# A change to a kernel

A Trainium2 kernel in raw Bass. Each change is traced through the code before it is run; then its result is given, and at the end why.

## The inputs

From the reference program:

~~~python
D_MODEL = 1024
BATCH = 1
SEQ = 1024
DEPTH = 2
DEC_BATCH = 1
DEC_SEQ = 64
PAST_LEN = 512
CHUNK = 64
HEAD_DIM = 64
N_EVEN = (DEPTH + 1) // 2
N_ODD = DEPTH // 2
EPS = 1e-6
ROPE_THETA = 10000.0
A_HEADS = 8
A_KV_HEADS = 2
IDX_HEADS = 8
IDX_DIM = 64
IDX_W_SCALE = (IDX_HEADS * IDX_DIM) ** -0.5
TOPK_MAX = 256
QBLOCK = 128
B_HEADS = 8
B_LEFT_CHUNKS = 8
B_WINDOW = B_LEFT_CHUNKS * CHUNK
B_MAX_REL = 128
C_HEADS = 16
C_KV_HEADS = 2
C_WINDOW = 128
C_LEFT_CHUNKS = C_WINDOW // CHUNK
D_FF = -(-8 * D_MODEL // (3 * 256)) * 256
EVEN_SIZES = (A_HEADS * HEAD_DIM, A_KV_HEADS * HEAD_DIM, A_KV_HEADS * HEAD_DIM,
              IDX_HEADS * IDX_DIM, IDX_DIM, IDX_HEADS,
              B_HEADS * HEAD_DIM, B_HEADS * HEAD_DIM, B_HEADS * HEAD_DIM)
EVEN_IN = (A_HEADS + 2 * A_KV_HEADS + 3 * B_HEADS) * HEAD_DIM + (IDX_HEADS + 1) * IDX_DIM + IDX_HEADS
EVEN_OUT = (A_HEADS + B_HEADS) * HEAD_DIM
ODD_IN = (C_HEADS + 2 * C_KV_HEADS) * HEAD_DIM
~~~

The reference program's inputs, by name, type and shape:

~~~text
x_prompt: float32 [1, 1024, 1024]
x_sample: float32 [1, 64, 1024]
cache_a_k: float32 [1, 1, 512, 2, 64]
cache_a_v: float32 [1, 1, 512, 2, 64]
cache_a_kidx: float32 [1, 1, 512, 64]
cache_b_k: float32 [1, 1, 512, 8, 64]
cache_b_v: float32 [1, 1, 512, 8, 64]
cache_c_k: float32 [1, 1, 128, 2, 64]
cache_c_v: float32 [1, 1, 128, 2, 64]
norm_mix: float32 [2, 1024]
norm_ffn: float32 [2, 1024]
w_in_even: float32 [1, 1024, 2888]
w_out_even: float32 [1, 1024, 1024]
a_q_norm: float32 [1, 64]
a_k_norm: float32 [1, 64]
idx_k_norm: float32 [1, 64]
b_q_norm: float32 [1, 64]
b_k_norm: float32 [1, 64]
b_rel_bias: float32 [1, 8, 257]
w_in_odd: float32 [1, 1024, 1280]
w_out_odd: float32 [1, 1024, 1024]
c_q_norm: float32 [1, 64]
c_k_norm: float32 [1, 64]
c_sinks: float32 [1, 16]
w_ffn_in: float32 [2, 1024, 5632]
w_ffn_out: float32 [2, 2816, 1024]
~~~

## The kernel

This version passes the check below. Parts that the changes do not touch are left out, as marked.

~~~python
from contextlib import ExitStack
import concourse.bass as bass
import numpy as np
from concourse import mybir
F32 = mybir.dt.float32
F32R = mybir.dt.float32r
BF16 = mybir.dt.bfloat16
I32 = mybir.dt.int32
ALU = mybir.AluOpType
ACT = mybir.ActivationFunctionType
AX = mybir.AxisListType
P = 128
D = 1024
KT = D // P
CHUNK = 64
HD = 64
SAMPLE, PROMPT, PAST = 64, 1024, 512
NTOK = SAMPLE + PROMPT
TILES = 1 + PROMPT // P
# ... lines 20 to 23 left out
TOPK_P, TOPK_S = 256, 144
MASKED = -1e30
SW = 512
IDX_SCALE = 512 ** -0.5
EVEN_GROUPS = [("ikv", 328, 3, 3), ("iq", 512, 0, 8), ("aq", 512, 8, 8),
               ("bq", 512, 8, 0), ("bk", 512, 8, 0), ("bv", 512, 0, 0)]
ODD_GROUPS = [("ckv", 256, 2, 2), ("cq0", 512, 8, 8), ("cq1", 512, 8, 8)]
def tile_cols(t):
    return (0, P) if t == 0 else (SAMPLE + P * (t - 1), SAMPLE + P * t)
def cuts_for(col_end):
    return 1 + max(i for i, (c0, _) in enumerate(CUTS) if c0 < col_end)
TOPK_TILES = [0] + list(range(3, TILES))
def score_width(t):
    return PAST + SAMPLE if t == 0 else P * t
PIECES = []
# ... lines 39 to 46 stand in the diff
_o = 0
for _t in TOPK_TILES:
    SCORE_OFF[_t] = _o
# ... lines 50 to 76 stand in the diff
        self.heads = 16 if kind == "C" else 8
        self.group = 4 if kind == "C" else 2
        self.steps = self.heads // self.group
        self.og_steps = 2 if kind == "C" else 4
        if kind == "A":
            self.blocks = list(range(8, 13)) if t == 0 else list(range(t))
        elif kind == "B":
            self.blocks = list(range(8, 13)) if t == 0 else list(range(max(0, t - 5), t))
        else:
            self.blocks = [8, 9] if t == 0 else list(range(max(0, t - 2), t))
        self.width = P * len(self.blocks) - (P - SAMPLE if t == 0 else 0)
# ... lines 88 to 93 left out
class Plan:
# ... lines 95 to 98 left out
        self.first = [sum(x.steps for x in jobs[:j]) for j in range(len(jobs) + 1)]
# ... lines 100 to 125 left out
    def bank_uses(self, j, what):
# ... lines 127 to 129 left out
        return [(what, j, i) for i in range(2 if job.kind == "C" else 1)]
    def last_step(self, g):
        j, i = self.groups[g]
        return self.first[j] + (i + 1) * self.jobs[j].og_steps - 1
    def groups_of(self, j):
        return sum(1 for x in self.groups if x[0] <= j)
    def probs_moved(self, n, x):
        return self.pt_base[n] + 1 + max(k for k, g in enumerate(self.pt_groups[n]) if any(u[0] == x for u in g))
    def count(self, kinds, use):
        return sum(1 for u in self.uses[:self.use_no[use] + 1] if u[0] in kinds)
# ... lines 140 to 156 stand in the diff
            done += 1
        out.append(done)
    return out
def spread_over_steps(done):
    free, start = [], {}
    for s, (j, i) in enumerate(EVEN_PLAN.steps):
        job = EVEN_PLAN.jobs[j]
        if job.kind == "A" and i == 0:
            start[job.t] = s
        free.append(max(680 * len(job.blocks), 2500) - 2.2 * job.width - 500)
    last = min(start[t] for t in TOPK_GROUPS[-1]) - 1
    todo = sum(item_cost(k) for k in range(done, len(ITEMS)))
    ratio, credit, out = todo / sum(free[:last]), 0, []
# ... lines 170 to 176 stand in the diff
    return out
UNIT_SHARE = 0.90
ITEMS_BY_UNIT = spread_over_units()
ITEMS_BY_STEP = spread_over_steps(ITEMS_BY_UNIT[-1])
def band_block(b):
    return (b - 8 if b >= 8 else 5 + b) % 6
def build(nc, a):
    ctx = ExitStack()
    with ctx:
# ... lines 186 to 191 left out
            def cut(self, name, shape, dt=F32):
                size = (int(np.prod(shape[1:])) * 4 + 31) // 32 * 32
                for s in self.spans:
                    if s[1] - s[0] >= size:
                        t = nc.alloc_sbuf_tensor_at(name, shape, dt, offset=s[0])
                        s[0] += size
                        return t
                raise ValueError(f"no room for {name}: {size} in {self.spans}")
        whole = Region((base, top))
# ... lines 201 to 217 left out
        neg_max = whole.cut("neg_max", [P, 6, 4])
        row_sum = whole.cut("row_sum", [P, 2, 16])
        row_inv = whole.cut("row_inv", [P, 8])
        raw_max = whole.cut("raw_max", [P, 6, 4])
        sink_e = whole.cut("sink_e", [P, 2, 16])
        cut_var = whole.cut("cut_var", [P, 3])
        cut_rstd = whole.cut("cut_rstd", [P, 3])
        tok_var = whole.cut("tok_var", [P, TILES])
        tok_rstd = whole.cut("tok_rstd", [P, TILES])
# ... lines 227 to 234 stand in the diff
        raw_at = whole.spans[0][0]
        raw = whole.cut("raw", [P, 4, SW])
        ring_hi_at = whole.spans[0][0]
        ring_hi = whole.cut("ring_hi", [P, RING, SW], F32R)
        ring_lo_at = whole.spans[0][0]
        ring_lo = whole.cut("ring_lo", [P, RING, SW], F32R)
        rest_at = whole.spans[0][0]
        xt_at = (top - KT * NTOK * 4) // 64 * 64
        xT = nc.alloc_sbuf_tensor_at("xT", [P, KT, NTOK], F32, offset=xt_at)
# ... lines 244 to 267 left out
        pr = Region((rest_at, xt_at))
        p_sq = pr.cut("p_sq", [P, 512])
        p_yn = pr.cut("p_yn", [P, 2, 512])
        p_rot = pr.cut("p_rot", [P, 512])
        p_out = pr.cut("p_out", [P, 3, 512])
# ... lines 273 to 278 stand in the diff
        hi_4, hi_8, hi_16 = [ring_hi_at + x * slot for x in (4, 8, 16)]
        lo_4, lo_8 = [ring_lo_at + x * slot for x in (4, 8)]
        idx_at = rest_at + 7 * 512 * 4
        count_flags, mask_flags, mask_cum = [], [], []
        for n, (at, at_2) in enumerate(((rest_at + 2048, rest_at + 6144), (raw_at, raw_at + 4096))):
            count_flags.append(nc.alloc_sbuf_tensor_at(f"count_flags{n}", [P, 2, 1024], BF16, offset=at))
            mask_cum.append(nc.alloc_sbuf_tensor_at(f"mask_cum{n}", [P, 1024], F32, offset=at))
            mask_flags.append(nc.alloc_sbuf_tensor_at(f"mask_flags{n}", [P, 1024], BF16, offset=at_2))
# ... lines 287 to 299 left out
        bias = [(behind_all if h < 7 else stream).cut(f"bias{h}", [P, 640]) for h in range(8)]
# ... lines 301 to 312 left out
        def bank(i):
            return s_banks[i // 2][:, 512 * (i % 2):512 * (i % 2) + 512] if i < 4 else banks[i - 4][:, :]
        def sem(name):
            return ctx.enter_context(nc.semaphore(name))
# ... lines 317 to 324 left out
        hi_done = sem("hi_done")
        lo_done = sem("lo_done")
# ... lines 327 to 349 left out
        ixt_mm = sem("ixt_mm")
        ixt_out = sem("ixt_out")
        piece_mm = sem("piece_mm")
        piece_relu = sem("piece_relu")
        piece_w = sem("piece_w")
# ... lines 355 to 360 stand in the diff
        silu_made = sem("silu_made")
        h_made = sem("h_made")
        h_hi_made = sem("h_hi_made")
        h_lo_made = sem("h_lo_made")
        dn_mm = sem("dn_mm")
# ... lines 366 to 400 left out
        EVEN0, OUT0, ODD0, OUT1 = 0, 6, 8, 11
        half_of = [0, 1, 0, 1, 0, 1, 0, 1, 0, 1, 0, 1, 0]
        half_of[OUT1], half_of[OUT1 + 1] = 0, 1
        FFN_SLICES = FGROUPS * 12
        first_slice = [8 * g + (FFN_SLICES if g >= ODD0 else 0) for g in range(len(groups))]
# ... lines 406 to 408 left out
        def wait_group(eng, g):
            if g < OUT0:
                eng.wait_ge(unit_mm, TILES * (g + 1))
            elif ODD0 <= g < OUT1:
                eng.wait_ge(unit_mm, TILES * (OUT0 + g - ODD0 + 1))
            else:
                layer = int(g >= OUT1)
                eng.wait_ge(out_mm, 24 * layer + (24 if g in (OUT0, OUT1) else 20))
        def group_free(eng, g):
            before = [x for x in range(g) if half_of[x] == half_of[g]]
            if before:
                wait_group(eng, before[-1])
# ... lines 421 to 429 left out
        def load_slice(eng, i, src, width):
            if i >= 4:
                eng.wait_ge(lo_done, i - 3)
            eng.dma_start(raw[:, i % 4, 0:width], src).then_inc(raw_in[i % 4], 16)
        def split_hi(eng, i, sl, width):
            eng.wait_ge(raw_in[i % 4], 16 * (i // 4 + 1))
            eng.activation(ring_hi[:, sl, 0:width], raw[:, i % 4, 0:width], ACT.Copy).then_inc(hi_done, 1)
        def split_lo(eng, i, sl, width):
            eng.wait_ge(hi_done, i + 1)
            eng.tensor_tensor(ring_lo[:, sl, 0:width], raw[:, i % 4, 0:width],
                              ring_hi[:, sl, 0:width].bitcast(F32), ALU.subtract).then_inc(lo_done, 1)
        def group_slices(fn, eng, g, ks):
            for k in ks:
                src, width = groups[g][k]
# ... lines 444 to 454 left out
        def stores(layer, u):
# ... lines 456 to 459 left out
            if name == "ikv":
                out.append((scr["akv"][t], (64, 320), slice(0, P)))
                pre, at = ("s", slice(0, 64)) if t == 0 else ("p", slice(r0, r0 + P))
# ... lines 463 to 465 left out
            elif name in ("aq", "bq", "bk", "bv"):
                out.append((scr[name][t], (0, 512), slice(0, P)))
                if name in ("bk", "bv") and (t == 0 or t >= 5):
                    at = slice(0, 64) if t == 0 else slice(r0 - 512, r0 - 512 + P)
# ... lines 470 to 537 left out
        def load_job(eng, layer, j):
# ... lines 539 to 543 left out
            if job.kind == "B" and job.t >= 2:
                done = job_of(plan.jobs, "B", job.t - 2)
# ... lines 546 to 548 left out
        def load_ffn(eng, layer):
            w1, w2 = a["w_up"][layer], a["w_down"][layer]
            first = ffn_slice[layer]
# ... lines 552 to 569 left out
        def _(sp):
# ... lines 571 to 592 left out
            wait_group(sp, OUT0 - 1)
# ... lines 594 to 598 left out
            for h in range(8):
                sp.dma_start(bias[h][:], a["bias"][:, h, :]).then_inc(bias_in, 16)
            for j in range(2, len(EVEN_JOBS)):
                load_job(sp, 0, j)
            sp.wait_ge(topk_step, len(ITEMS))
# ... lines 604 to 644 left out
        def pe_norm_spread(pe, n, c):
            pe.wait_ge(diag_made, 3 * (n // 2) + c + 1)
            pe.matmul(bank(5 + c)[:, 0:384], ones[:], n_diag[:], start=True, stop=True).then_inc(rstd_spread, 1)
# ... lines 648 to 653 left out
        def pe_index_transpose(pe, u):
# ... lines 655 to 666 left out
            else:
                for i in range(4):
                    mm = pe.transpose(bank(3)[:, P * i:P * i + P], p_out[:, v % 3, P * i:P * i + P], ident[:])
            mm.then_inc(ixt_mm, 1)
        def ixt_no(v):
            return sum(1 for x in range(v) if UNITS[0][x][0] == 0 or UNITS[0][x][1] in TOPK_TILES)
        def ik_pair(v):
            return p_out[:, v % 3, 384:512]
        def pe_piece(pe, i):
            t, h, c, w, _ = PIECES[i]
            if i == 0:
# ... lines 678 to 688 stand in the diff
                width = (EVEN_GROUPS, ODD_GROUPS)[layer][g][1]
                c0, c1 = tile_cols(t)
                uu = UBASE[layer] + u
                if uu >= 3:
                    pe.wait_ge(unit_read, uu - 2)
                if layer and u < 3:
                    pe.wait_ge(dn_add, 24 * FGROUPS - 3 + u)
                out = bank(uu % 3)[:, 0:width]
                for k in range(KT):
                    if g == 0:
                        wait_xn(pe, n_norm, 8 * (cuts_for(c1) - 1) + k)
                    if t == 0:
                        pe.wait_ge(lo_done, first_slice[g0 + g] + k + 1)
# ... lines 702 to 758 left out
        def pe_attention(pe, layer):
            plan, s, b_ = plans[layer], asem[layer], (eb, cb)[layer]
            n_steps = len(plan.steps)
            def transposes(use):
                what, j, i = use
                job, n = plan.jobs[j], plan.use_no[use]
                if n:
                    before = plan.uses[n - 1]
                    if before[0] == "o":
                        pe.wait_ge(s.o_scaled, plan.count("o", before))
                    else:
                        pe.wait_ge(s.qk_out, plan.count("qk", before))
                if what == "o":
                    pe.wait_ge(s.inv_wide, plan.count("o", use))
# ... lines 773 to 849 left out
        def pe_out_project(pe, layer, g0, n_norm):
            plan, s = plans[layer], asem[layer]
            pe.wait_ge(s.o_lo, len(plan.groups))
            for v in range(24):
# ... lines 854 to 857 left out
                for k in range(KT):
                    if v in (0, 4):
                        pe.wait_ge(lo_done, first_slice[g0 + m // 4] + k + 1)
                    sl, col = 8 * half_of[g0 + m // 4] + k, P * (m % 4)
# ... lines 862 to 870 left out
        def pe_ffn(pe, layer, n_norm):
            first = ffn_slice[layer]
            ub, db = 6 * FGROUPS * layer, 24 * FGROUPS * layer
            def up(par, n, i, peeled):
                for f in range(2):
                    for c, (c0, w) in enumerate(CUTS):
# ... lines 877 to 881 left out
                        for part in range(2):
                            out = bank(2 * (q % 2) + part)[:, 0:w]
                            for k in range(KT):
                                if peeled and f == 0 and part == 0:
                                    wait_xn(pe, n_norm, 8 * c + k)
                                if q == 0 and part == 0:
                                    pe.wait_ge(lo_done, i + (k + 1))
                                col, sl = 256 * part + P * f, 8 * peeled + k
# ... lines 890 to 896 left out
            def down(par, n, i, d, last):
                pe.wait_ge(h_lo_made, n)
                for v in range(24):
# ... lines 900 to 903 left out
                    for f in range(2):
                        if m in (0, 4) and c == 0:
                            pe.wait_ge(lo_done, i + (2 * f + m // 4 + 1))
                        sl = 8 + 2 * f + m // 4
                        col = P * (m % 4)
# ... lines 909 to 928 left out
        TOK_MADE = 4
        def norm_square(eng, n, q):
# ... lines 931 to 936 left out
            if n == 0:
                eng.tensor_tensor(n_sq[:, q % 2, 0:w], x, x, ALU.mult).then_inc(sq_made, 1)
# ... lines 939 to 958 left out
        def act_gained_hi(act, n, q):
            c, k = divmod(q, KT)
            c0, w = CUTS[c]
            if n and q % 2 == 0:
                if q >= 4:
                    wait_xn(act, n, q - 4)
                act.activation(n_y[:, q // 2 % 2, 0:w], xT[:, k, c0:c0 + w], ACT.Copy, scale=norm_gain[:, n, k:k + 1])
            act.activation(act_hi[:, k, c0:c0 + w], xT[:, k, c0:c0 + w], ACT.Copy,
                           scale=norm_gain[:, n, k:k + 1]).then_inc(xn_hi, 1)
        def act_store(act, layer, v):
            if 0 <= v < len(UNITS[layer]):
# ... lines 970 to 975 stand in the diff
                name, width, nh, nr, _ = spec(layer, u)
                uu = UBASE[layer] + u
                act_store(act, layer, u - 2)
                if nh:
                    act.wait_ge(unit_mm, uu + 1)
# ... lines 981 to 983 left out
                    sq = act.activation(p_sq[:, 0:64 * nh], bank(uu % 3)[:, 0:64 * nh], ACT.Square)
                    if copied((name,)):
# ... lines 986 to 992 left out
                        sq = act.activation(p_out[:, u % 3, c0:c0 + 128], bank(uu % 3)[:, c0:c0 + 128], ACT.Copy,
                                            scale=tok_rstd[:, t:t + 1])
                        if name == "ikv":
                            sq = act.activation(idx_w[:, t, :], bank(uu % 3)[:, 320:328], ACT.Copy,
                                                scale=tok_idx[:, t:t + 1])
                    sq.then_inc(unit_sq, 1)
# ... lines 999 to 1004 stand in the diff
                        gg, tt = UNITS[0][v]
                        if gg == 0:
                            dst = ikT[:, 1536:1600] if tt == 0 else ikT[:, P * (tt - 1):P * tt]
                            src = bank(3)[:, 0:SAMPLE if tt == 0 else P]
                        else:
                            dst, src = iqT[:, TOPK_TILES.index(tt), :, :].rearrange("p a b -> p (a b)"), bank(3)
                        act.activation(dst, src, ACT.Copy).then_inc(ixt_out, 1)
                    for i in range(pieces_by(u - 1), pieces_by(u)):
                        tt, h, c, w, _ = PIECES[i]
# ... lines 1014 to 1020 stand in the diff
                        o = SCORE_OFF[tt] + c
# ... lines 1022 to 1027 stand in the diff
            plan, s, b_ = plans[layer], asem[layer], (eb, cb)[layer]
            n_steps = len(plan.steps)
            def bank7(use):
                what, j, i = use
                job, n = plan.jobs[j], plan.use_no[use]
                act.wait_ge(s.tr_mm, n + 1)
                if what == "q":
                    if j >= 2:
                        act.wait_ge(s.qk_mm, plan.first[j - 1])
                    act.activation(b_["qT"][:, j % 2, 512 * i:512 * i + 512], bank(7), ACT.Copy).then_inc(s.qk_out, 1)
                    return
                cols = SAMPLE if job.t == 0 else P
                if job.kind == "B":
                    if job.t >= 2:
                        act.wait_ge(s.qk_mm, plan.first[job_of(plan.jobs, "B", job.t - 2) + 1])
# ... lines 1043 to 1050 left out
            def copy_out(g):
# ... lines 1052 to 1054 left out
                act.activation(b_["y"][:, :], bank(6), ACT.Copy).then_inc(s.o_copy, 1)
# ... lines 1056 to 1065 left out
            def exps(n):
# ... lines 1067 to 1070 left out
                if job.kind == "C":
                    act.wait_ge(s.mx, 2 * n + 2)
                    for x in range(4):
                        L = b_["L"][n % 3][:, 256 * x:256 * x + w]
                        at = 4 * i + 2 * (x % 2) + x // 2
                        act.activation(L, L, ACT.Exp, bias=neg_max[:, n % 6, x:x + 1], scale=HD ** -0.5,
                                       accum_out=row_sum[:, j % 2, at:at + 1])
# ... lines 1078 to 1081 left out
                for x in range(2):
                    act.wait_ge(s.logit, 2 * n + x + 1)
                    L = b_["L"][(2 * n + x) % 3][:, 0:w]
                    act.activation(L, L, ACT.Exp, bias=neg_max[:, n % 6, x:x + 1], scale=-1.0,
                                   accum_out=row_sum[:, j % 2, 2 * i + x:2 * i + x + 1]).then_inc(s.prob, 1)
            def probs_out(m):
                job = plan.jobs[plan.steps[m][0]]
                for x, group in enumerate(plan.pt_groups[m]):
# ... lines 1090 to 1096 left out
                    act.activation(b_["PT"][:, c:c + w], bank(4 + no % 2)[:, 0:w], ACT.Copy).then_inc(s.pt_out, 1)
            for use in plan.early[-1]:
                bank7(use)
            for n in range(n_steps + plan.tail):
                for use in plan.early[n]:
                    bank7(use)
                if n and plan.late[n - 1]:
                    out_hi(plan.group_no[plan.late[n - 1][0][1:]])
                if 0 <= n - plan.tr_lag < n_steps:
                    probs_out(n - plan.tr_lag)
# ... lines 1107 to 1113 stand in the diff
            group_slices(split_hi, act, g0, range(4, KT))
            group_slices(split_hi, act, g0 + 1, range(KT))
            def up_slices(v):
                if v >= 20:
                    if v == 20:
                        wait_group(act, g0 + 1)
# ... lines 1120 to 1125 left out
        def act_ffn(act, layer):
            ub, db = 6 * FGROUPS * layer, 24 * FGROUPS * layer
            def pieces(par, n, fresh=False, between=lambda q: None):
                for q in range(6):
# ... lines 1130 to 1134 left out
                    act.activation(silu_out[:, q % 2, 0:w], bank(2 * (q % 2))[:, 0:w], ACT.Silu).then_inc(silu_made, 1)
# ... lines 1136 to 1141 left out
            wait_group(act, (OUT0, OUT1)[layer])
# ... lines 1143 to 1160 left out
        def _(act):
# ... lines 1162 to 1166 left out
                    act_gained_hi(act, 0, 8 * c + k)
                    if c == 0 and k % 2 == 0:
                        load_x(act, 1 + k // 4, 4 * (k // 2 % 2))
                    if c == 0:
                        group_slices(split_hi, act, 0, [k])
# ... lines 1172 to 1177 stand in the diff
            act_project(act, 1, ODD0)
            group_slices(split_hi, act, OUT1, range(4))
            act_attention(act, 1)
            act_out_project(act, 1, OUT1, 3)
            act_ffn(act, 1)
        def pool_project(pool, layer, g0):
            n_groups = len((EVEN_GROUPS, ODD_GROUPS)[layer])
            def tables(u):
                name, width, nh, nr, t = spec(layer, u)
# ... lines 1187 to 1198 left out
                for dst, src, gn in ((cos_g, cos, gains), (sin_g, sin, gains_sw)):
                    ins = pool.tensor_tensor(
# ... lines 1201 to 1203 left out
                ins.then_inc(unit_tab, 1)
            def token_rstd(c):
                ts, done = slice(3 * c, 3 * c + 3), TOK_MADE * (3 * layer + c)
                pool.wait_ge(tok_mean, 3 * layer + c + 1)
                pool.tensor_tensor(tok_rstd[:, ts], tok_var[:, ts], neg_half[:, 0:3], ALU.pow).then_inc(tok_made, 1)
                pool.wait_ge(tok_made, done + 1)
                pool.tensor_tensor(tok_r2[:, ts], tok_rstd[:, ts], tok_rstd[:, ts], ALU.mult).then_inc(tok_made, 1)
                pool.wait_ge(tok_made, done + 2)
                pool.tensor_scalar(tok_r2[:, ts], tok_r2[:, ts], 1.0 / HD, None, ALU.mult).then_inc(tok_made, 1)
                pool.tensor_scalar(tok_idx[:, ts], tok_rstd[:, ts], IDX_SCALE, None, ALU.mult).then_inc(tok_made, 1)
                pool.wait_ge(tok_made, done + TOK_MADE)
            def rstd(u):
                name, width, nh, nr, t = spec(layer, u)
# ... lines 1217 to 1224 left out
                pool.tensor_scalar(hr, head_ss[:, b, 0:nh], tok_r2[:, t:t + 1], EPS,
                                   ALU.mult, ALU.add).then_inc(unit_rstd, 1)
# ... lines 1227 to 1229 left out
                pool.tensor_scalar(hr, hr, tok_rstd[:, t:t + 1], None, ALU.mult).then_inc(unit_rstd, 1)
            tables(0)
            for u, (g, t) in enumerate(UNITS[layer]):
# ... lines 1233 to 1239 left out
                if layer == 0:
                    for i in range(pieces_by(u - 1), pieces_by(u)):
# ... lines 1242 to 1246 left out
                        if h:
                            pool.tensor_tensor(score[:, o:o + w], score[:, o:o + w], relu_w[:, i % 2, 0:w],
                                               ALU.add).then_inc(piece_add, 1)
                        else:
                            if tt and c + w == score_width(tt):
                                sc = score[:, o + w - P:o + w]
                                ins = pool.tensor_tensor(sc, sc, band_mask[:, 512:640], ALU.add)
                            else:
                                ins = pool.engine_nop()
                            ins.then_inc(piece_add, 1)
# ... lines 1257 to 1327 left out
        def dve_norm_acc(dve, n, c, k):
# ... lines 1329 to 1331 left out
            done = 7 * (3 * n + c) + k - 1
# ... lines 1333 to 1335 left out
            if k == 1:
                if n % 2 and c:
                    dve.wait_ge(sq_summed, 3 * (n // 2) + c)
                first = n_sq[:, (q - 1) % 2, 0:w]
            else:
                dve.wait_ge(sq_acc, done)
                first = acc
            dve.tensor_tensor(acc, first, n_sq[:, q % 2, 0:w], ALU.add).then_inc(sq_acc, 1)
        def dve_norm_rstd(dve, n, c):
            no = 3 * (n // 2) + c + 1
            dve.wait_ge(sq_summed, no)
            dve.tensor_scalar(cut_var[:], bank(5 + c)[:, 384:387], 1.0 / D, EPS, ALU.mult, ALU.add).then_inc(var_made, 1)
            dve.wait_ge(rstd_made, no)
            dve.tensor_tensor(n_diag[:].rearrange("p (i t) -> p i t", i=3),
                              ident[:].rearrange("p (o t) -> p o t", o=1).to_broadcast([P, 3, P]),
                              cut_rstd[:].rearrange("p (i o) -> p i o", o=1).to_broadcast([P, 3, P]),
                              ALU.mult).then_inc(diag_made, 1)
        def dve_norm_y(dve, n, q):
# ... lines 1354 to 1359 left out
            dve.scalar_tensor_tensor(n_y[:, q % 2, 0:w], xT[:, k, c0:c0 + w], norm_gain[:, n, k:k + 1],
                                     bank(5 + c)[:, 0:w], ALU.mult, ALU.mult).then_inc(y_made, 1)
# ... lines 1362 to 1383 left out
        def dve_token_mean(dve, layer, c):
            ts = slice(3 * c, 3 * c + 3)
            dve.wait_ge(tok_sum, 3 * layer + c + 1)
            dve.tensor_scalar(tok_var[:, ts], bank(5 + c)[:, ts], 1.0 / D, EPS, ALU.mult, ALU.add).then_inc(tok_mean, 1)
        def topk_item(dve, k, phase):
            what, g, t, bit = ITEMS[k]
            tiles = TOPK_GROUPS[g]
            g0 = TOPK_TILES.index(tiles[0])
            gs = slice(g0, g0 + len(tiles))
# ... lines 1393 to 1429 stand in the diff
                ins = dve.tensor_scalar(flags, sc, kth_t, None, ALU.is_equal)
            elif what == "scan":
                ins = dve.tensor_tensor_scan(cum, flags, flags, 0.0, ALU.add, ALU.bypass)
            elif what == "first":
                ins = dve.scalar_tensor_tensor(flags, cum, topk_left[:, c:c + 1], flags, ALU.is_le, ALU.mult)
            elif what == "select":
                ins = dve.scalar_tensor_tensor(flags, sc, kth_t, flags, ALU.is_gt, ALU.add)
            else:
                ins = dve.tensor_scalar(sc, flags, -1.0, -MASKED, ALU.add, ALU.mult)
            ins.then_inc(topk_step, 1)
        def dve_project(dve, layer):
            n_units = len(UNITS[layer])
            def sums(u):
                name, width, nh, nr, t = spec(layer, u)
                if nh:
                    n = count_units(normed, layer, u)
                    dve.wait_ge(unit_sq, n)
                    dve.tensor_reduce(head_ss[:, n % 2, 0:nh], p_sq[:, 0:64 * nh].rearrange("p (h d) -> p h d", h=nh),
                                      AX.X, ALU.add).then_inc(unit_ss, 1)
            def finish(u):
                name, width, nh, nr, t = spec(layer, u)
# ... lines 1451 to 1462 left out
                if nh:
# ... lines 1464 to 1467 left out
                    dve.tensor_tensor(heads(yn), heads(ps[:, 0:cols]), r, ALU.mult).then_inc(unit_read, 1)
                elif nr:
                    dve.tensor_scalar(yn, ps[:, 0:cols], tok_rstd[:, t:t + 1], None, ALU.mult).then_inc(unit_read, 1)
                else:
                    dve.tensor_scalar(out, ps[:, 0:cols], tok_rstd[:, t:t + 1], None, ALU.mult).then_inc(unit_read, 1)
# ... lines 1473 to 1476 left out
                if not nr:
                    g = gains[gain_of(name)][:, 0:64].rearrange("p (o d) -> p o d", o=1).to_broadcast([P, hn, HD])
                    dve.tensor_tensor(heads(out), heads(yn), g, ALU.mult).then_inc(unit_out, 1)
# ... lines 1480 to 1489 left out
                dve.tensor_tensor(r2[:, :, 0:32], y2[:, :, 32:64], s_[:, :, 0:32], ALU.mult).then_inc(unit_rot, 1)
                dve.tensor_tensor(r2[:, :, 32:64], y2[:, :, 0:32], s_[:, :, 32:64], ALU.mult).then_inc(unit_rot, 1)
                dve.wait_ge(unit_rot, 2 * n)
                ins = dve.tensor_tensor(out, out, p_rot[:, 0:cols], ALU.add)
                if name == "ikv":
                    ins.then_inc(unit_rot2, 1)
                    dve.wait_ge(unit_rot2, u + 1)
                    dve.tensor_copy(p_out[:, u % 3, 384:448], p_out[:, u % 3, 0:64])
                    ins = dve.tensor_copy(p_out[:, u % 3, 448:512], p_out[:, u % 3, 0:64])
                ins.then_inc(unit_out, 1)
            for u in range(n_units):
# ... lines 1501 to 1503 left out
                if u:
                    if layer == 0 and ITEMS_BY_UNIT[u - 1]:
                        dve.wait_ge(topk_step, ITEMS_BY_UNIT[u - 1])
# ... lines 1507 to 1517 left out
        def dve_attention(dve, layer):
# ... lines 1519 to 1536 left out
            def mask_logits(n):
# ... lines 1538 to 1541 left out
                if job.kind == "C":
                    if n >= 3:
                        dve.wait_ge(s.pt_mm, plan.pt_base[n - 2])
                    L = b_["L"][n % 3][:, :].rearrange("p (h x) -> p h x", h=4)[:, :, 0:w]
# ... lines 1546 to 1557 left out
                for x in range(2):
                    head = 2 * i + x
                    if job.kind == "B":
# ... lines 1561 to 1566 left out
                        add = bias[head][:, first_col:first_col + w]
                    elif job.t in (1, 2):
                        add = band_mask[:, first_col:first_col + w]
                    else:
                        if head == 0:
                            dve.wait_ge(topk_step, MASK_DONE[job.t])
                        add = score[:, SCORE_OFF[job.t]:SCORE_OFF[job.t] + w]
# ... lines 1574 to 1589 left out
            for i in range(3):
                if layer == 0:
                    ins = dve.memset(b_["L"][i][:, 512 + SAMPLE:640], 0.0)
# ... lines 1593 to 1717 left out
    row, col = np.arange(P)[:, None] // CHUNK, np.arange(640)[None, :] // CHUNK
    d["band_mask"] = np.where((col >= row) & (col <= 8 + row), 0.0, MASKED).astype(f)
    col = np.arange(256)[None, :] // CHUNK
# ... lines 1721 to 1772 left out
~~~

## The check

Each version is built for the chip and then run in the instruction-level simulator with its race detector on. The run must end, and the outputs must be finite and agree with the reference within bounds. A version can fail by a data race, a semaphore race, a deadlock, NaN or inf, wrong values, a read of memory that it has not written, or a refusal by the build. The simulator fills memory that was never written with NaN and refuses most reads of bytes that still belong to an earlier tile. The race detector takes semaphore waits and drains, with what follows from them, as order. Queue order serves between TensorE's matmuls and transposes, except in the row-tile case below; on another engine it does not order a compute instruction's write after an earlier compute instruction's read, whatever the distance. It also counts as data races, when nothing orders them, two engines on one PSUM bank and 32-partition quadrant, reads included; two matmuls from different row tiles of one tiling mode into one bank and quadrant; and two Pool instructions in which different Q7 cores both read or both write the same 16 partitions, the cores being counted from each operand's start partition. A wait on an engine's compute instruction covers its earlier compute instructions. Most reads of SBUF or PSUM bytes last written under another tensor's name are refused, padding included.

## Change 1, to the kernel above

~~~diff
--- before.py
+++ after.py
@@ -39,8 +39,8 @@
 for _t in TOPK_TILES:
     _n = score_width(_t)
     _parts = [(0, _n)] if _n <= 512 else [(0, _n // 2), (_n // 2, _n // 2)]
-    for _h in range(8):
-        for _i, (_c, _w) in enumerate(_parts):
+    for _i, (_c, _w) in enumerate(_parts):
+        for _h in range(8):
             PIECES.append((_t, _h, _c, _w, _h == 7 and _i == len(_parts) - 1))
 PIECE_END = {p[0]: i + 1 for i, p in enumerate(PIECES)}
 SCORE_OFF = {}
@@ -50,27 +50,35 @@
     _o += score_width(_t)
 SCORE_COLS = _o
 TOPK_GROUPS = [[0, 3, 4], [5, 6], [7, 8]]
+SIGN_TILES = (0, 6, 8)
 ITEMS = []
+SIGN_COUNTS = []
+SIGN_AFTER = []
 for _g, _tiles in enumerate(TOPK_GROUPS):
-    for _b in [-1] + list(range(30, -1, -1)):
-        _counts = [("count", _g, _t, _b) for _t in _tiles]
-        if _b != -1:
-            _counts[1:1] = [("take", _g, None, _b)]
-        ITEMS += _counts
-        if 0 in _tiles:
-            ITEMS += [("enough_sample", _g, None, _b)]
-        ITEMS += [("enough", _g, None, _b)]
-        if _b:
-            ITEMS += [("candidate", _g, None, 30 if _b == -1 else _b - 1)]
-    ITEMS += [("take", _g, None, -2)]
+    _ts = next(_t for _t in _tiles if _t in SIGN_TILES)
+    _plain = [_t for _t in _tiles if _t != _ts]
+    ITEMS += [("count", _g, _t, -1) for _t in _tiles]
+    ITEMS += [("enough", _g, _t, -1) for _t in (_ts, _plain)] + [("candidate", _g, None, -1)]
+    for _b in range(30, -1, -1):
+        SIGN_COUNTS.append((_ts, _b))
+        SIGN_AFTER.append(len(ITEMS))
+        ITEMS += [("count", _g, _t, _b) for _t in _plain]
+        ITEMS += [("enough", _g, _plain, _b), ("enough_sign", _g, _ts, _b), ("candidate", _g, None, _b)]
+    ITEMS += [(_w, _g, _ts, -3) for _w in ("part", "step", "next", "count", "enough_next", "fix")]
     ITEMS += [("count", _g, _t, -2) for _t in _tiles] + [("left", _g, None, -2)]
     for _t in _tiles:
         ITEMS += [(_w, _g, _t, -2) for _w in ("equal", "scan", "first", "select", "mask")]
 MASK_CHAIN = ("scan", "first", "select", "mask")
 MASK_DONE = {x[2]: k + 1 for k, x in enumerate(ITEMS) if x[0] == "mask"}
+SIGN_NO = {(_t, _b): _i + 1 for _i, (_t, _b) in enumerate(SIGN_COUNTS)}
+def inside_round(k):
+    return ITEMS[k][0] in MASK_CHAIN or ITEMS[k][3] >= -1 and k and ITEMS[k - 1][:2] != ("candidate", ITEMS[k][1]) \
+        and ITEMS[k - 1][1] == ITEMS[k][1]
+def sign_counts_by(done):
+    return sum(1 for x in ITEMS[:done] if x[0] == "enough_sign")
 FIRST_PIECE_UNIT = 12
 def pieces_by(u):
-    return min(len(PIECES), max(0, (u - FIRST_PIECE_UNIT + 1) * 7 // 2))
+    return min(len(PIECES), max(0, (u - FIRST_PIECE_UNIT + 1) * 7 // 4 * 2))
 class Job:
     def __init__(self, kind, t):
         self.kind, self.t = kind, t
@@ -140,17 +148,18 @@
 EVEN_PLAN, ODD_PLAN = Plan(EVEN_JOBS, 1, 2), Plan(ODD_JOBS, 2, 3)
 def item_cost(k):
     what, _, t, _ = ITEMS[k]
-    return 170 + (score_width(t) if t is not None else 0)
+    wide = what in ("count", "equal", "scan", "first", "select", "mask")
+    return 170 + (score_width(t) if wide else 60)
 def spread_over_units():
     done, out, credit = 0, [], 0
     for u in range(len(EVEN_GROUPS) * TILES):
         _, width, nh, nr = EVEN_GROUPS[u // TILES]
         made = [PIECES[i][3] for i in range(pieces_by(u - 1), pieces_by(u))]
-        pe_time = 10 * width + sum(1.7 * w for w in made)
+        pe_time = 10 * width + sum(0.85 * w for w in made)
         cols = HD * max(nh, nr) if nh or nr else width
         passes = 1 + 2 * bool(nh) + 3 * bool(nr)
         credit = min(credit, 3000) + pe_time * UNIT_SHARE - passes * cols - 500
-        while done < len(ITEMS) and (credit > 0 or ITEMS[done][0] in MASK_CHAIN):
+        while done < len(ITEMS) and (credit > 0 or inside_round(done)):
             if pieces_by(u - 2) < PIECE_END[TOPK_GROUPS[ITEMS[done][1]][-1]]:
                 break
             credit -= item_cost(done)
@@ -170,7 +179,7 @@
     for s in range(len(free)):
         credit += free[s] * ratio
         due = max([MASK_DONE[t] for t in TOPK_TILES if start[t] <= s + 1] + [0])
-        while done < len(ITEMS) and (credit > 0 or done < due):
+        while done < len(ITEMS) and (credit > 0 or done < due or inside_round(done)):
             credit -= item_cost(done)
             done += 1
         out.append(done)
@@ -227,8 +236,9 @@
         tok_r2 = whole.cut("tok_r2", [P, TILES])
         tok_idx = whole.cut("tok_idx", [P, TILES])
         n_topk = len(TOPK_TILES)
-        kth, candidate, at_least, topk_k, topk_left = [
-            whole.cut(n, [P, n_topk]) for n in ("kth", "candidate", "at_least", "topk_k", "topk_left")]
+        kth, at_least, sign_sum, kth_step, kth_next, topk_k, topk_left = [
+            whole.cut(n, [P, n_topk])
+            for n in ("kth", "at_least", "sign_sum", "kth_step", "kth_next", "topk_k", "topk_left")]
         enough = whole.cut("enough", [P, n_topk], I32)
         act_hi = whole.cut("act_hi", [P, KT, NTOK], F32R)
         act_lo = whole.cut("act_lo", [P, KT, NTOK], F32R)
@@ -273,6 +283,9 @@
         ikT = pr.cut("ikT", [P, 1600])
         relu_w = pr.cut("relu_w", [P, 2, 512])
         relu_o = pr.cut("relu_o", [P, 2, 512])
+        sign_out = [nc.alloc_sbuf_tensor_at(f"sign_out{n}", [P, 1024], BF16, offset=at)
+                    for n, at in enumerate((pr.spans[0][0], raw_at + 6144))]
+        assert pr.spans[0][0] + 2048 <= xt_at
         xr = Region((xt_at, top))
         score = xr.cut("score", [P, SCORE_COLS])
         iqT = xr.cut("iqT", [P, len(TOPK_TILES), 4, P])
@@ -355,6 +368,7 @@
         piece_add = sem("piece_add")
         idxcache_in = sem("idxcache_in")
         topk_step = sem("topk_step")
+        sign_made = sem("sign_made")
         out_mm = sem("out_mm")
         out_add = sem("out_add")
         upf_mm = sem("upf_mm")
@@ -678,11 +692,11 @@
                 pe.wait_ge(idxcache_in, 32)
             if h == 0 and c == 0:
                 pe.wait_ge(ixt_out, ixt_no(TILES + t) + 1)
-            if i >= 2:
-                pe.wait_ge(piece_relu, i - 1)
+            if i >= 4 and i % 2 == 0:
+                pe.wait_ge(piece_relu, i - 2)
             r = 64 * (h % 2)
             k0 = (1024 if t == 0 else 0) + c
-            pe.matmul(bank(4 + i % 2)[:, 0:w], iqT[r:r + 64, TOPK_TILES.index(t), h // 2, :],
+            pe.matmul(bank(4 + i % 4)[:, 0:w], iqT[r:r + 64, TOPK_TILES.index(t), h // 2, :],
                       ikT[r:r + 64, k0:k0 + w], start=True, stop=True).then_inc(piece_mm, 1)
         def pe_project(pe, layer, n_norm, g0):
             for u, (g, t) in enumerate(UNITS[layer]):
@@ -970,6 +984,12 @@
                 act.wait_ge(unit_out, UBASE[layer] + v + 1)
                 for dst, (c0, c1), rows in stores(layer, v):
                     act.dma_start(dst, p_out[rows, v % 3, c0:c1]).then_inc(stored[v % 3], 16)
+        def act_sign(act, i, phase):
+            t, b = SIGN_COUNTS[i]
+            c, w = TOPK_TILES.index(t), score_width(t)
+            act.wait_ge(topk_step, SIGN_AFTER[i])
+            act.activation(sign_out[phase][:, 0:w], score[:, SCORE_OFF[t]:SCORE_OFF[t] + w], ACT.Sign,
+                           bias=kth[:, c:c + 1], scale=-1.0, accum_out=sign_sum[:, c:c + 1]).then_inc(sign_made, 1)
         def act_project(act, layer, g0):
             n_groups = len((EVEN_GROUPS, ODD_GROUPS)[layer])
             for u, (g, t) in enumerate(UNITS[layer]):
@@ -999,6 +1019,7 @@
                 if t < KT and g + 1 < n_groups:
                     group_slices(split_hi, act, g0 + g + 1, [t])
                 if layer == 0:
+                    signs = range(sign_counts_by(ITEMS_BY_UNIT[u - 1] if u else 0), sign_counts_by(ITEMS_BY_UNIT[u]))
                     v = u - 2
                     if 0 <= v < 2 * TILES and (UNITS[0][v][0] == 0 or UNITS[0][v][1] in TOPK_TILES):
                         act.wait_ge(ixt_mm, ixt_no(v) + 1)
@@ -1014,7 +1035,7 @@
                         act.wait_ge(piece_mm, i + 1)
                         if i >= 2:
                             act.wait_ge(piece_w, i - 1)
-                        act.activation(relu_o[:, i % 2, 0:w], bank(4 + i % 2)[:, 0:w], ACT.Relu).then_inc(piece_relu, 1)
+                        act.activation(relu_o[:, i % 2, 0:w], bank(4 + i % 4)[:, 0:w], ACT.Relu).then_inc(piece_relu, 1)
                         act.wait_ge(piece_relu, i + 1)
                         if i >= 2:
                             act.wait_ge(piece_add, i - 1)
@@ -1022,6 +1043,8 @@
                         dst = relu_w[:, i % 2, 0:w] if h else score[:, o:o + w]
                         act.activation(dst, relu_o[:, i % 2, 0:w], ACT.Copy,
                                        scale=idx_w[:, tt, h:h + 1]).then_inc(piece_w, 1)
+                    for i in signs:
+                        act_sign(act, i, 0)
             act_store(act, layer, len(UNITS[layer]) - 2)
             act_store(act, layer, len(UNITS[layer]) - 1)
         def act_attention(act, layer):
@@ -1107,7 +1130,15 @@
                 for use in plan.late[n]:
                     copy_out(plan.group_no[use[1:]])
                 if n < n_steps:
+                    signs = []
+                    if layer == 0:
+                        done = ITEMS_BY_STEP[n - 1] if n else ITEMS_BY_UNIT[-1]
+                        signs = range(sign_counts_by(done), sign_counts_by(ITEMS_BY_STEP[n]))
+                    for i in signs[:1]:
+                        act_sign(act, i, 1)
                     exps(n)
+                    for i in signs[1:]:
+                        act_sign(act, i, 1)
         def act_out_project(act, layer, g0, n_norm):
             pl, s = plans[layer], asem[layer]
             act.wait_ge(s.pv_mm, len(pl.steps))
@@ -1172,6 +1203,7 @@
             act_project(act, 0, EVEN0)
             group_slices(split_hi, act, OUT0, range(4))
             act.wait_ge(piece_add, len(PIECES))
+            act.wait_ge(lo_done, first_slice[OUT0] + 4)
             act_attention(act, 0)
             act_out_project(act, 0, OUT0, 1)
             act_ffn(act, 0)
@@ -1393,37 +1425,56 @@
             if k == 0 or ITEMS[k - 1][1] != g:
                 dve.wait_ge(piece_add, PIECE_END[tiles[-1]])
             before = k
-            if what == "count" and k and ITEMS[k - 1][0] in ("count", "take") and bit >= -1 and ITEMS[k - 1][3] == bit:
-                before = k - 1
-                if tiles.index(t) == 1 and bit >= 0:
-                    before = k - 2
-            elif what == "count" and k and ITEMS[k - 1][0] == "count":
-                before = k - 1
-            elif what == "take" and bit >= 0:
-                before = k - 1
-            elif what == "enough" and ITEMS[k - 1][0] == "enough_sample":
-                before = k - 1
+            if what in ("count", "enough", "enough_sign") and k and ITEMS[k - 1][3] == bit:
+                if what == "count" and ITEMS[k - 1][0] == "count":
+                    before = k - 1
+                elif what == "enough" and ITEMS[k - 1][0] == "enough":
+                    before = k - 1
+                elif what == "enough_sign":
+                    before = k - 1
             if before > 0:
                 dve.wait_ge(topk_step, before)
-            if t is not None:
+            if what in ("count", "equal", "scan", "first", "select", "mask"):
                 c, w = TOPK_TILES.index(t), score_width(t)
                 sc = score[:, SCORE_OFF[t]:SCORE_OFF[t] + w]
                 kth_t, flags, cum = kth[:, c:c + 1], mask_flags[phase][:, 0:w], mask_cum[phase][:, 0:w]
+            elif what in ("part", "step", "next", "enough_sign", "enough_next", "fix"):
+                c = TOPK_TILES.index(t)
+                col = slice(c, c + 1)
             if what == "count":
-                bound, op = (candidate, ALU.is_ge) if bit >= 0 else (kth, ALU.is_ge if bit == -1 else ALU.is_gt)
-                ins = dve.tensor_scalar(count_flags[phase][:, tiles.index(t) % 2, 0:w], sc, bound[:, c:c + 1], None, op, ALU.add,
-                                        accum_out=at_least[:, c:c + 1])
+                bound = kth_next if bit == -3 else kth
+                ins = dve.tensor_scalar(count_flags[phase][:, tiles.index(t) % 2, 0:w], sc, bound[:, c:c + 1], None,
+                                        ALU.is_gt if bit == -2 else ALU.is_ge, ALU.add, accum_out=at_least[:, c:c + 1])
             elif what == "candidate":
-                ins = dve.scalar_tensor_tensor(candidate[:, gs].bitcast(I32), kth[:, gs].bitcast(I32), 1 << bit,
-                                               enough[:, gs], ALU.bitwise_xor, ALU.bitwise_xor)
-            elif what in ("enough", "enough_sample"):
-                es = slice(0, 1) if what == "enough_sample" else slice(max(g0, 1), gs.stop)
-                op, factor = (ALU.is_lt, -1.0) if bit < 0 else (ALU.is_ge, float(1 << bit))
-                ins = dve.tensor_scalar(enough[:, es], at_least[:, es], float(TOPK_S if es.start == 0 else TOPK_P),
-                                        factor, op, ALU.mult)
-            elif what == "take":
-                ins = dve.tensor_tensor(kth[:, gs].bitcast(I32), kth[:, gs].bitcast(I32), enough[:, gs],
-                                        ALU.bitwise_xor)
+                if bit:
+                    ins = dve.scalar_tensor_tensor(kth[:, gs].bitcast(I32), kth[:, gs].bitcast(I32),
+                                                   1 << (30 if bit < 0 else bit - 1), enough[:, gs],
+                                                   ALU.bitwise_xor, ALU.bitwise_xor)
+                else:
+                    ins = dve.tensor_tensor(kth[:, gs].bitcast(I32), kth[:, gs].bitcast(I32), enough[:, gs],
+                                            ALU.bitwise_xor)
+            elif what == "enough":
+                ts = t if isinstance(t, list) else [t]
+                es = slice(TOPK_TILES.index(ts[0]), TOPK_TILES.index(ts[-1]) + 1)
+                ins = dve.tensor_scalar(enough[:, es], at_least[:, es], float(TOPK_P if ts[0] else TOPK_S),
+                                        -1.0 if bit < 0 else float(1 << bit), ALU.is_lt, ALU.mult)
+            elif what == "enough_sign":
+                dve.wait_ge(sign_made, SIGN_NO[(t, bit)])
+                short = score_width(t) - 2 * (TOPK_P if t else TOPK_S)
+                ins = dve.tensor_scalar(enough[:, col], sign_sum[:, col], float(short) + 0.25, float(1 << bit),
+                                        ALU.is_gt, ALU.mult)
+            elif what == "part":
+                ins = dve.tensor_scalar(kth_step[:, col], kth[:, col], 0.7 * 2.0 ** -23, None, ALU.mult)
+            elif what == "step":
+                ins = dve.scalar_tensor_tensor(kth_step[:, col], kth[:, col], -0.7 * 2.0 ** -23, kth_step[:, col],
+                                               ALU.mult, ALU.max)
+            elif what == "next":
+                ins = dve.tensor_tensor(kth_next[:, col], kth_step[:, col], kth[:, col], ALU.add)
+            elif what == "enough_next":
+                ins = dve.tensor_scalar(at_least[:, col], at_least[:, col], float(TOPK_P if t else TOPK_S), None, ALU.is_ge)
+            elif what == "fix":
+                ins = dve.scalar_tensor_tensor(kth[:, col], kth_step[:, col], at_least[:, col], kth[:, col],
+                                               ALU.mult, ALU.add)
             elif what == "left":
                 ins = dve.tensor_tensor(topk_left[:, gs], topk_k[:, gs], at_least[:, gs], ALU.subtract)
             elif what == "equal":
~~~

### Trace

**Step 1. Hunks.**
- PIECES loops: parts outside, heads inside.
- ITEMS: `take` goes; sign rounds, `SIGN_AFTER`, `SIGN_NO` and `inside_round` come; `pieces_by` is made even.
- Costs and both spreads: item distribution.
- Small tensors: `candidate` goes; `sign_sum`, `kth_step`, `kth_next` come (+64 bytes).
- `sign_out[0]` lies behind `relu_o`, `sign_out[1]` at raw_at + 6144; semaphore `sign_made`.
- pe_piece and the Relu: banks 4..7 by `i % 4`, new wait.
- `act_sign`, called in projection and attention; new ACT wait on `lo_done`.
- `topk_item`: waits and operations.

**Step 2. Piece order.** Widths are 576, 384, 512, 640, 768, 896, 1024, giving 16+8+8+16+16+16+16 = 96 pieces. Tile ranges in i are unchanged, so `PIECE_END` is too. `h == 0 and c == 0` is still a tile's first piece. For h = 0, ACT writes its part of score directly and Pool adds h = 1..7. Does Pool now add to the same part in adjacent instructions? Yes, but tiles 3 and 4 have one part and did so already. The Pool waits are in left-out, unchanged lines. The band mask still goes on at h = 0 of the last part.

**Step 3. Banks.** Each part has 8 heads, so i % 2 == h % 2: banks 4 and 6 take row tile 0, banks 5 and 7 row tile 64. No bank mixes row tiles. Piece i follows the reader of piece i-4, which needs piece_relu >= i-3. At i = 4 the wait is 2 and covers pieces 4 and 5; at i = 94 it is 92, covering relus 90 and 91 for pieces 94 and 95. The odd piece is covered.

**Step 4. Banks 6 and 7 against other users.** Earlier: DVE reads bank(5+c) in `dve_token_mean`. Piece 0 waits for ixt_out of unit 9, which needs unit_out of unit 9, made on DVE after `tok_rstd` for tile 8 exists. Ordered. Later: for attention's first transpose into bank 7, n = 0, and the printed `if n:` in `transposes` adds no wait. Piece 95 is in bank 7 and falls at u = 39, as (39-11)*7//4*2 = 98. If units run group by group, bk units up to 44 have nh = 8, so ACT's unit_sq, then DVE's unit_read, then PE's wait for `unit_read, uu - 2` put PE behind that Relu.

**Step 5. Schedule functions.** `inside_round(0)` is falsy. A group's first item has a previous item of another group: not inside. After a candidate: not inside. Everything else with bit >= -1 is inside, so a round never splits over units or steps, and `sign_counts_by` counts whole rounds. `MASK_DONE` keys stay integers. The list-valued t of `enough` reaches neither `score_width` nor `TOPK_TILES.index(t)`.

**Step 6. DVE waits, group 0, ts = 0, plain [3, 4].** Bit -1: the counts use flag slots 0, 1, 0, and the third waits for 1, covering the slot reuse. `enough` for 0 waits for all; `enough` for [3, 4] waits k-1, covering the counts. Bit 30: count 3 waits k (the candidate), count 4 waits k-1, still the candidate. `enough` waits k. `enough_sign` waits k-1 and then sign_made; it writes another column and the earlier candidate's read is covered. The candidate waits k. In group 1, `count` -2 of tile 6 waits k-1, which includes `fix`. All dependences are held.

**Step 7. ACT against DVE.** `act_sign` waits for `SIGN_AFTER[i]`, which includes the candidate that wrote kth and the older `enough_sign` that read sign_sum. Can kth be overwritten during the Sign? The candidate follows `enough_sign`, which waited for `sign_made, SIGN_NO`. The two sign_out writes in a row are ordered through the same loop. Sign and accum_out into fp32 are legal with SBUF operands; the bias is a [P,1] operand, which the Trainium skill's ScalarE page allows.

**Step 8. Arithmetic.** kth now holds the trial value; enough = (count < K) * bit undoes the toggle, and the candidate also toggles the next bit. At bit 0 only the undo remains. In the negative branch, 0 ^ -1 ^ 2^30 gives 0xBFFFFFFF, not NaN. The sign sum is w - ge - gt. Not enough: ge <= K-1 gives at least short + 2. Enough without ties gives at most short. With kth equal to the K-th value, ge = K and gt = K-1 give short + 1, misjudged. Does this break the result? The search then ends one float below the value. The step is 0.7 to 1.4 ulp, so kth + step rounds to the next float, also below a power of two on the negative side (1.4 half ulps). The exact count at `kth_next` decides and `fix` adds it. If the K-th value is 0, the exact first count keeps the positive branch at 0, which is right. `count` -2 then restores at_least before `left`.

**Step 9. Buffers.** sign_out[1] is raw slot 3. Slice 51 is read there by split_hi on ACT and by split_lo; the new wait `first_slice[OUT0] + 4` = 52 covers both, as split_lo waits for hi_done. Later slices: sp has `wait_ge(topk_step, len(ITEMS))`, which follows all signs. The count and mask flags use raw_at to +6144, disjoint. sign_out[0] starts behind relu_o, 28928 bytes past rest_at, ends at 30976, and the assert guards it. The total cannot be formed with cuts left out. Attention tensors may overlie it; sp's waits at lines 594 to 598 are left out. Nobody reads sign_out.

**Step 10. Deadlock.** Projection: ACT signs come after its unit_sq and pieces of unit u, and the groups wait for pieces from pieces_by(u-2), so DVE can reach its items. Attention: the first sign stands before exps(n), the others after it, and exps waits for logits. A cycle needs DVE to run step n's items before mask_logits(n). The bound `start[t] <= s + 1` says step s's masks serve step s+1, which fits items after mask_logits(s). The loop itself is left out. The new lo_done wait needs slices 48 to 51 only, whose hi parts ACT has just issued.

**Step 11. Weighing.** No printed line shows a fault. The riskiest new access is the write to raw slot 3, closed by `act.wait_ge(lo_done, first_slice[OUT0] + 4)`. Remaining risks are an unprinted load over sign_out[0] while the last projection signs run, and the order of DVE items in attention. A pass is the likelier outcome.

Verdict before the run: it passes the check (chance of passing: 70 in 100).

### Result

The version passed the check. It also gave the right result on a Trainium2 chip.

## Why change 1 passed

A near version failed with a data race:

~~~text
RaceCondition: Single-core race (core 0)
WRITE(sign_out1_116) without proper synchronization with prior op READ(raw_93) which is Pool instruction #352, but this WRITE is only synchronized with Pool instructions through #348.
Prior Instruction I-24191 :  PL TensorTensor wait:S[hi_done]>=52 out=[dt.float32r@ring_lo_95_set+1536:[[8192, 128], [1, 512]]] in=[dt.float32@raw_93_set+1536:[[2048, 128], [1, 512]], dt.float32@ring_hi_94_set+1536:[[8192, 128], [1, 512]]] op=AluOpType.subtract  update:S[lo_done]++1
[cut]
~~~

From that version to this one:

~~~diff
--- before.py
+++ after.py
@@ -1204,4 +1204,5 @@
             group_slices(split_hi, act, OUT0, range(4))
             act.wait_ge(piece_add, len(PIECES))
+            act.wait_ge(lo_done, first_slice[OUT0] + 4)
             act_attention(act, 0)
             act_out_project(act, 0, OUT0, 1)
~~~

The riskiest spot is `sign_out[1]`, placed at `raw_at + 6144`. A `raw` slot is 512 × 4 = 2048 bytes, so this is exactly slot 3, and 1024 BF16 values fill it. Slice 51 uses that slot (51 % 4 = 3). `group_slices(split_hi, act, OUT0, range(4))` makes only the high parts of slices 48 to 51. The low parts are made by Pool, which reads `raw` later.

The near version lacks `act.wait_ge(lo_done, first_slice[OUT0] + 4)`. The message names the pair: a write to `sign_out1` against a Pool read of `raw` at +1536, which is 3 × 512. That Pool instruction waits for `hi_done` >= 52, so it is the low part of slice 51. ACT was ordered only through Pool #348, and the read is #352. With `first_slice[OUT0]` = 48 the added wait asks for 52, the value that this very instruction brings.

The deciding rule comes from the check and the message: a write needs a semaphore path after another engine's earlier read. In the top-k arithmetic, the misjudged exact case (`short` + 1) is mended by the count at `kth_next` and by `fix`.

The trace in hindsight. The forecast was right. Step 9 decided it: it found slice 51 in slot 3 and closed it with the wait for 52; the near run confirms both. Recounted: 96 pieces, 98 for unit 39 before `pieces_by` caps it at 96, 28928 and 30976 bytes, `short` + 1 for the exact K-th value. Step 2 (Pool's waits), step 4 (unit order), step 9 (loads over `sign_out[0]`) and step 10 (order of DVE items in attention) leaned on left-out lines. The pass settles these doubts for the simulator, and the right result on the chip agrees; neither shows which unseen line closes them.

To carry over. When a new scratch tensor aliases a staging slot, list every engine that reads the slot, and check that the writer waits for the last reader's semaphore at the count of the last slice in that slot. A wait on an earlier instruction of that reading engine is not enough.
